# A change to a kernel

A Trainium2 kernel in raw Bass. Each change is traced through the code before it is run; then its result is given, and at the end why.

## The inputs

From the reference program:

~~~python
D_MODEL = 1024
BATCH = 1
SEQ = 256
DEPTH = 2
N_ATTN = (DEPTH + 1) // 2
N_LRU = DEPTH // 2
N_DENSE = (DEPTH + 1) // 2
N_MOE = DEPTH // 2
N_HEADS = 8
HEAD_DIM = D_MODEL // N_HEADS // 2
V_DIM = 2 * HEAD_DIM
Q_BLOCK = 128
SCALE = HEAD_DIM ** -0.5
NEG_INF = -1e30
NUM_BUCKETS = 32
MAX_EXACT = NUM_BUCKETS // 2
MAX_DISTANCE = 128
D_RNN = 1280
N_LRU_BLOCKS = 10
LRU_BLOCK = D_RNN // N_LRU_BLOCKS
CONV_WIDTH = 4
LRU_C = 8.0
D_FF = 2816
N_EXPERTS = 8
TOP_K = 2
D_FF_EXPERT = 3584
NORM_EPS = 1e-6
SUBLN_EPS = 1e-5
kernel_name = "hybrid_diffattn_rglru_moe"
~~~

The reference program's inputs, by name, type and shape:

~~~text
x: float32 [1, 256, 1024]
norm_mix: float32 [2, 1024]
norm_ffn: float32 [2, 1024]
norm_final: float32 [1024]
rel_bias: float32 [32, 8]
attn_w_qkv: float32 [1, 1024, 3072]
attn_w_o: float32 [1, 1024, 1024]
attn_lambda_q1: float32 [1, 64]
attn_lambda_k1: float32 [1, 64]
attn_lambda_q2: float32 [1, 64]
attn_lambda_k2: float32 [1, 64]
attn_subln: float32 [1, 128]
lru_w_in: float32 [1, 1024, 2560]
lru_conv_w: float32 [1, 4, 1280]
lru_conv_b: float32 [1, 1280]
lru_gate_a_w: float32 [1, 10, 128, 128]
lru_gate_a_b: float32 [1, 1280]
lru_gate_x_w: float32 [1, 10, 128, 128]
lru_gate_x_b: float32 [1, 1280]
lru_lambda: float32 [1, 1280]
lru_w_out: float32 [1, 1280, 1024]
ffn_w_gate: float32 [1, 1024, 2816]
ffn_w_up: float32 [1, 1024, 2816]
ffn_w_down: float32 [1, 2816, 1024]
moe_router: float32 [1, 1024, 8]
moe_w_gate: float32 [1, 8, 1024, 3584]
moe_w_up: float32 [1, 8, 1024, 3584]
moe_w_down: float32 [1, 8, 3584, 1024]
~~~

## The kernel

This version passes the check below. Parts that the changes do not touch are left out, as marked.

~~~python
import math
from contextlib import ExitStack
import numpy as np
import concourse.bass as bass
from concourse import mybir
F32 = mybir.dt.float32
F32R = mybir.dt.float32r
BF16 = mybir.dt.bfloat16
I32 = mybir.dt.int32
ALU = mybir.AluOpType
ACT = mybir.ActivationFunctionType
AX_X = mybir.AxisListType.X
P = 128
# ... lines 14 to 19 left out
def build_trunk(nc, x, norm_mix, norm_ffn, norm_final, rel_bias, w_qkv, w_o, lq1, lk1, lq2, lk2, subln,
                w_in, conv_w, conv_b, ga_w, ga_b, gx_w, gx_b, lam_p, w_out,
                f_gate, f_up, f_down, router, m_gate, m_up, m_down, out):
    _, S, D = x.shape
    NB = S // P
# ... lines 25 to 32 left out
    RB = R // P
    FF = f_gate.shape[2]
    E = m_gate.shape[1]
# ... lines 36 to 39 left out
    EC = len(WIDTHS)
    FC = FF // CW
    XP = 3
# ... lines 43 to 83 left out
    COUNT = [w // 256 for w in WIDTHS]
# ... lines 85 to 127 left out
    x_rows = nc.dram_tensor("x_rows", [S + P, D], F32).ap()
    with ExitStack() as ctx:
        def sb(name, shape, dt=F32):
            return ctx.enter_context(nc.sbuf_tensor(name, shape, dt))
        def sem(name):
            return ctx.enter_context(nc.semaphore(name))
# ... lines 134 to 136 left out
        xres = sb("xres", [P, NB, D])
        hn = sb("hn", [P, NB, D])
        gain = sb("gain", [P, D])
# ... lines 140 to 142 left out
        work = sb("work", [P, 10760])
        ident = sb("ident", [P, P])
# ... lines 145 to 148 left out
        small = sb("small", [P, 466])
        neg_lam = small[:, 0:1]
        ss = small[:, 2:4]
        rstd = small[:, 4:6]
        nt = small[:, 6:8]
        lam_e = small[:, 10:12]
        ntmp = small[:, 12:14]
        sd = small[:, 8:10]
# ... lines 157 to 164 left out
        warm = small[:, 370:375]
# ... lines 166 to 182 left out
        ss4 = small[:, 426:430].rearrange("p (b h) -> p b h", b=NB)
# ... lines 184 to 187 left out
        slot_cur = small[:, 382:384]
# ... lines 189 to 191 left out
        add_rows = small[:, 387:388].bitcast(I32)
# ... lines 193 to 213 left out
        wga = work[:, 7680:8960].rearrange("p (n e) -> p n e", n=RB)
        wgx = work[:, 8960:10240].rearrange("p (n e) -> p n e", n=RB)
        hs = work[:, 7680:10240].rearrange("p (n t) -> p n t", n=RB)
        xb = work[:, 10240:10240 + 2 * 259].rearrange("p (n t) -> p n t", n=2)
        xc = hn[:, 0, :].rearrange("p (j n t) -> p j n t", j=2, n=2)
        ig = hn[:, 1, 512:1024].rearrange("p (n t) -> p n t", n=2)
        root_row = hn[:, 1, 0:S]
        yT_hi = split[:, 0:2560].rearrange("p (n t) -> p n t", n=RB)
        yT_lo = split[:, 2560:5120].rearrange("p (n t) -> p n t", n=RB)
        act_e = work[:, 0:WIDE]
        xtf = work[:, 0:2048] .rearrange("p (c t) -> p c t", c=KC)
        rt_b = [work[:, 2048 + 16 * k:2064 + 16 * k].rearrange("p (b e) -> p b e", b=NB) for k in range(12)]
        H_PARTS = ((0, slice(0, 1024)), (1, slice(0, 512)), (1, slice(512, 1024)))
        y_hi = split[:, 4096:5120]
        y_lo = split[:, 5120:6144]
        onehot = split[:, 6144:6400].rearrange("p (b s) -> p b s", b=NB)
        onehotT = split[:, 6400:6656]
        eT_hi = [split[:, 2048 * k:2048 * k + 1024].rearrange("p (s t) -> p s t", s=8) for k in range(2)]
        eT_lo = [split[:, 2048 * k + 1024:2048 * k + 2048].rearrange("p (s t) -> p s t", s=8) for k in range(2)]
        fetched = work[:, 8704:9728]
        row_squares = work[:, 8704:9728]
        pair = work[:, 2240:2368].rearrange("p (b e f) -> p b e f", b=NB, e=E)
        above = work[:, 2368:2496].rearrange("p (b e f) -> p b e f", b=NB, e=E)
        bound = work[:, 2496:2560].rearrange("p (e f) -> p e f", e=E)
# ... lines 238 to 243 stand in the diff
            return x_ring[:, s, :] if s < XR else w_ring[:, s - XR, :]
        def head_cols(w, m):
            return w.rearrange("p (c n) -> p c n", c=KC)[:, :, P * m:P * m + P]
        sel16 = sb("sel16", [P, NB, E], BF16)
        ps = ctx.enter_context(nc.psum_tensor("ps", [P, 8, 512], F32))
        GB, UB, TB, D0 = 0, 2, 4, 6
# ... lines 250 to 260 left out
        in_small, in_gain, in_lru, in_rel, rel_out = (sem("in_small"), sem("in_gain"),
# ... lines 262 to 264 left out
        x_ready, sq_ready, var_ready, root_ready, hn_ready = (sem("x_ready"), sem("sq_ready"), sem("var_ready"),
                                                              sem("root_ready"), sem("hn_ready"))
# ... lines 267 to 276 left out
        cur_ok = sem("cur_ok")
# ... lines 278 to 284 left out
        oh_ok, oht_ps, oht_ok = sem("oh_ok"), sem("oht_ps"), sem("oht_ok")
        gat_ps, gat_hi, gat_lo = sem("gat_ps"), sem("gat_hi"), sem("gat_lo")
        es_ok, ea_ok, et_ps, eh_ok, el_ok = sem("es_ok"), sem("ea_ok"), sem("et_ps"), sem("eh_ok"), sem("el_ok")
        ys_hi, ys_lo, sc_ps, sc_ok, out_done = sem("ys_hi"), sem("ys_lo"), sem("sc_ps"), sem("sc_ok"), sem("out_done")
        member_ok, slot_ps, slot_ok, ys_ok = sem("member_ok"), sem("slot_ps"), sem("slot_ok"), sem("ys_ok")
        slot_link, col_ok, y_done = sem("slot_link"), sem("col_ok"), sem("y_done")
# ... lines 291 to 296 stand in the diff
        sroot_ps, sroot_ok = sem("sroot_ps"), sem("sroot_ok")
        root_ps, gate_raw, ixs_ok = sem("root_ps"), sem("gate_raw"), sem("ixs_ok")
        in_w0, w0_hi, w0_lo, rel_scaled = sem("in_w0"), sem("w0_hi"), sem("w0_lo"), sem("rel_scaled")
        in_g, g_ps, gcol_ok, rw_ok = sem("in_g"), sem("g_ps"), sem("gcol_ok"), sem("rw_ok")
        sum_ps, rstd_ok, hcol_lo = sem("sum_ps"), sem("rstd_ok"), sem("hcol_lo")
        INIT = 32
        block = ctx.enter_context(nc.Block())
        @block.sync
        def _(sp):
            for b in range(NB):
                sp.dma_start(xres[:, b, :], x[0, b * P:(b + 1) * P, :]).then_inc(in_x[b], 16)
            def load(n, src, uses=0):
                if n >= WR:
                    sp.wait_ge(lo_ready, uses * PASS + (n - land_back(n) + 1))
                dst = land(n)[:, 0:src.shape[1] * src.shape[2]]
                sp.dma_start(dst.rearrange("p (c n) -> p c n", c=src.shape[1]), src).then_inc(landed[land_slot(n)], 16)
            for part in range(2):
                sp.dma_start(land(0)[:, 1024 * part:1024 * part + 1024].rearrange("p (c n) -> p c n", c=4),
# ... lines 315 to 317 left out
            for n in range(WR, P_MOE):
                if n == P_IN - 3:
                    sp.wait_ge(on_ready, 4)
                    sp.dma_start(gain[:, :], norm_ffn[1:2, :].to_broadcast([P, D])).then_inc(in_gain, 16)
                    sp.dma_start(wga, ga_w[0].rearrange("n d e -> d n e")).then_inc(in_lru, 16)
                    sp.dma_start(wgx, gx_w[0].rearrange("n d e -> d n e")).then_inc(in_lru, 16)
                load(n, static[n])
            sp.wait_ge(y_ok, 4)
# ... lines 326 to 333 stand in the diff
                with nc.sync.Fori(E, total) as p:
                    e = nc.sync.value_load(small[0:1, bass.ds(p + (312 - E), 1)].bitcast(I32), min_val=0,
# ... lines 336 to 348 stand in the diff
            nc.gpsimd.memset(tri[:, :], 0.0).then_inc(pool_link, 1)
            pool.wait_ge(pool_link, 2)
            nc.gpsimd.affine_select(out=ident[:, :], in_=ident[:, :], compare_op=ALU.not_equal, fill=1.0,
                                    base=0, pattern=[[-1, P]], channel_multiplier=1).then_inc(consts, 1)
            with nc.allow_non_contiguous_dma(reason="small parameters"):
# ... lines 354 to 363 left out
                buckets = [bucket_of(n, BUCKETS, BUCKETS // 2, 128) for n in range(S)]
                single = BUCKETS // 2
                nc.gpsimd.tensor_copy(rel_row[:, P - 1:P - 1 + single], relT[:, 0:single])
                for k in range(single, BUCKETS):
                    n0, n1 = P - 1 + buckets.index(k), P - 1 + S - buckets[::-1].index(k)
                    ins = nc.gpsimd.tensor_copy(rel_row[:, n0:n1], relT[:, k:k + 1].to_broadcast([HEADS, n1 - n0]))
# ... lines 370 to 372 left out
                for k, a in enumerate((lq1, lk1, lq2, lk2)):
                    pool.dma_start(lamv[:, k, :], a[0:1, :].to_broadcast([P, HD])).then_inc(in_small, 16)
                pool.dma_start(rw[:, :, :], router[0].rearrange("(c p) e -> p c e", p=P)).then_inc(in_small, 16)
            pool.wait_ge(rel_out, 16)
            skew = bass.AP(rel_scratch.tensor, 0, [[1, P], [3 * P, HEADS], [1, S]])
# ... lines 378 to 384 left out
                           allow_small_or_imprecise_dtypes=True).then_inc(late_consts, 1)
            for b in range(NB):
                nc.gpsimd.iota(member[:, b, 0:1], pattern=[[1, 1]], base=1 + P * b, channel_multiplier=1,
# ... lines 388 to 393 stand in the diff
            pool.wait_ge(ix_ok, RB // 2)
            pool.wait_ge(sqt_ok, 2)
            nc.gpsimd.tensor_tensor(ix[:, RB // 2:RB, :], ix[:, RB // 2:RB, :], hs[:, RB // 2:RB, :],
                                    ALU.mult).then_inc(ixs_ok, 1)
            pool.wait_ge(in_gain, 16)
            for k, (b, o) in enumerate(H_PARTS):
                pool.wait_ge(x_ready, 10 + k)
                nc.gpsimd.tensor_tensor(hn[:, b, o], xres[:, b, o], gain[:, o], ALU.mult).then_inc(xg_ok, 1)
            pool.dma_start(x_rows[0:S, :].rearrange("(b p) n -> p b n", p=P), xres[:, :, :]).then_inc(rows_in_x, 16)
            pool.dma_start(x_rows[S:S + P, :], xres[:, 0, :]).then_inc(rows_in_x, 16)
# ... lines 404 to 409 stand in the diff
                nc.gpsimd.indirect_dma_start(out=fetched, out_offset=None, in_=h_rows[:, :],
                                             in_offset=bass.IndirectOffsetOnAxis(ap=fetch_rows, axis=0),
                                             ).then_inc(rows_in_h, 16)
            def add_back(p):
                pool.wait_ge(ys_ok, p)
                pool.wait_ge(cur_ok, p)
                pool.wait_ge(rows_in_x, p * 16 + (INIT - 16))
                nc.gpsimd.sem_inc(pool_go, 1)
                nc.gpsimd.indirect_dma_start(out=x_rows[:, :],
                                             out_offset=bass.IndirectOffsetOnAxis(ap=add_rows, axis=0),
                                             in_=y_rows, in_offset=None, compute_op=ALU.add).then_inc(rows_in_x, 16)
            pool.wait_ge(rows_in_h, INIT)
            fetch(0)
            pool.wait_ge(route_ok, 1)
            pool.wait_ge(last_ok, 1)
            last = nc.gpsimd.value_load(last_pass.bitcast(I32), min_val=E - 1, max_val=E + XP - 1)
            with nc.gpsimd.Fori(1, last) as p:
# ... lines 427 to 437 stand in the diff
            done = [0]
            def copy(out, in_):
                return nc.scalar.activation(out, in_, ACT.Copy)
# ... lines 441 to 448 left out
            def square_sums(t):
                if t:
                    nc.scalar.activation(warm[:, t:t + 1], nt[:, 0:1], ACT.Sqrt)
                else:
                    act.wait_ge(consts, 1)
                    nc.scalar.activation(warm[:, 0:1], ident[:, 0:1], ACT.Sqrt)
                for b in range(NB):
                    square_sum(t, b)
            def square_sum(t, b):
# ... lines 458 to 461 left out
                if (t, b) == (3, 1):
                    act.wait_ge(sq_ready, 2 * t + 1)
                nc.scalar.activation(row_squares if t == 3 else hn[:, b, :], xres[:, b, :], ACT.Square,
                                     accum_out=ss[:, b:b + 1]).then_inc(sq_ready, 1)
            def xt_gain(g, chunks, banks, count):
                for c in chunks:
                    act.wait_ge(xt_ps, count + c + 1)
                    o = 256 * (c // len(banks))
                    nc.scalar.activation(xt_hi[:, c, :], ps[:, banks[c % len(banks)], o:o + 256], ACT.Copy,
                                         scale=gcol[:, g + c:g + c + 1]).then_inc(xt_hi_ok, 1)
            def root(t):
                act.wait_ge(var_ready, t + 1)
                nc.scalar.activation(sd, nt, ACT.Sqrt).then_inc(root_ready, 1)
            def xt_sub(count, banks, c0):
                for j, b in enumerate(banks):
                    act.wait_ge(xt_ps, count + j + 1)
                    nc.scalar.activation(xt_hi[:, c0 + 2 * j:c0 + 2 * j + 2, :].rearrange("p c t -> p (c t)"), ps[:, b, :],
                                         ACT.Copy, scale=sub_col).then_inc(xt_hi_ok, 1)
            def exps(h):
                act.wait_ge(masked, 4 * (h + 1))
                for c in range(2):
                    for b in range(2):
                        seg = ex[:, h % 2, c, 256 * (1 - b):256 + 128 * (1 - b)]
                        k = 2 * c + b
                        nc.scalar.activation(seg, seg, ACT.Exp, bias=mx[:, h % 2, k:k + 1], scale=-1.0,
                                             accum_out=es[:, h % 2, k:k + 1]).then_inc(exp_done, 1)
# ... lines 488 to 490 left out
            def o_square(j):
                act.wait_ge(o_done, 2 * j + 2)
                nc.scalar.activation(o_sq[:, 4 * (j % 2):4 * (j % 2) + 4, :].rearrange("p n e -> p (n e)"),
                                     ps[:, O_BANKS[j], :], ACT.Square).then_inc(osq_ok, 1)
# ... lines 495 to 501 left out
            def head_root(k):
                act.wait_ge(ovar, k + 1)
                nc.scalar.activation(oss[:, 1, 8 * k:8 * k + 8], oss[:, 0, 8 * k:8 * k + 8],
                                     ACT.Sqrt).then_inc(oroot, 1)
# ... lines 506 to 546 left out
            nc.scalar.activation(lt[:, 1, :], lt[:, 0, :], ACT.Exp, scale=-1.0).then_inc(de_ok, 1)
# ... lines 548 to 586 left out
            for i in range(FC + 1):
                last = i == FC
# ... lines 589 to 596 left out
                for b in range(NB):
                    cols = 256 if last else CW
                    nc.scalar.activation(act_f[:, b, 0:cols], ps[:, b, 0:cols], ACT.Silu,
                                         scale=rstd[:, b:b + 1]).then_inc(fs, 1)
# ... lines 601 to 611 left out
            def recurrence_gates(j):
# ... lines 613 to 625 left out
                for m in range(2):
                    b = 2 * j + m
                    nc.scalar.activation(rt[:, b, :], ra[:, b, :], ACT.Tanh,
                                         scale=decay[:, b:b + 1]).then_inc(t_ok, 1)
# ... lines 630 to 636 left out
            for g in range(2):
                n0, n1 = g * RB // 2, (g + 1) * RB // 2
                nc.scalar.activation(hs[:, n0:n1, :], rt[:, n0:n1, :], ACT.Sqrt, scale=-1.0).then_inc(sqt_ok, 1)
            hi_upto(P_IN + RB - 1)
            for b in range(RB):
                nc.scalar.activation(ra[:, b, :], ra[:, b, :], ACT.Exp, scale=decay2[:, b:b + 1]).then_inc(a_ok, 1)
# ... lines 643 to 670 left out
            copy(xtf[:, 0:4, P:S], ps[:, 6, :].rearrange("p (c t) -> p c t", c=4)).then_inc(xtf_a, 1)
            act.wait_ge(xt_ps, 31)
            copy(xtf[:, 4:6, P:S], ps[:, 7, 0:256].rearrange("p (c t) -> p c t", c=2)).then_inc(xtf_a, 1)
# ... lines 674 to 684 left out
            def full_row(b):
                act.wait_ge(gat_ps, 4)
                nc.scalar.activation(hn[:, b, :], hn[:, b, :], ACT.Copy, scale=rstd[:, b:b + 1]).then_inc(hn_ready, 1)
            def expert(p, final=False):
# ... lines 689 to 698 left out
                def eT_split_hi(i):
                    act.wait_ge(et_ps, p * EC + (i + 1))
                    n = WIDTHS[i] // P
                    copy(eT_hi[i % 2][:, 0:n, :].rearrange("p s t -> p (s t)"),
                         ps[:, TB:TB + n // 4, :].rearrange("p a n -> p (a n)")).then_inc(eh_ok, 1)
                def silu(i):
# ... lines 705 to 710 left out
                    nc.scalar.activation(act_e[:, 0:n], ps[:, GB:GB + n // 512, :].rearrange("p a n -> p (a n)"),
                                         ACT.Silu, scale=slot_root if isinstance(p, int) else 1.0).then_inc(es_ok, 1)
                hi_run(0, 3)
                if not isinstance(p, int):
                    act.wait_ge(piece_used, p * PASS + P_MOE)
                    act.wait_ge(cur_ok, p)
                    act.wait_ge(rows_in_x, p * 16 + (INIT - 16))
                    nc.scalar.activation(y_rows, ps[:, D0:D0 + 2, :].rearrange("p a n -> p (a n)"), ACT.Copy,
                                         scale=slot_cur[:, 1:2]).then_inc(ys_ok, 1)
# ... lines 720 to 725 left out
                hi_run(8, 11)
                silu(1)
                hi_run(12, 12)
# ... lines 729 to 734 stand in the diff
                silu(3)
                eT_split_hi(2)
                hi_run(34, 34)
# ... lines 738 to 740 left out
                if not final:
# ... lines 742 to 747 left out
            act.wait_ge(route_ok, 1)
            act.wait_ge(last_ok, 1)
            last = nc.scalar.value_load(last_pass.bitcast(I32), min_val=E - 1, max_val=E + XP - 1)
# ... lines 751 to 783 stand in the diff
            done = [0]
            V = nc.vector
            def link(ins):
# ... lines 787 to 789 left out
            def lo_upto(n):
                while done[0] <= n:
                    k = done[0]
                    dve.wait_ge(hi_ready, k + 1)
                    V.tensor_tensor(w_lo[:, half_slot(k), :], land(k), w_hi[:, half_slot(k), :].bitcast(F32),
                                    ALU.subtract).then_inc(lo_ready, 1)
                    done[0] += 1
            def rsqrt(out, var, root_of, tmp, last=None):
                link(V.reciprocal(out, root_of))
                link(V.scalar_tensor_tensor(tmp, out, -0.5, out, ALU.mult, ALU.mult))
                link(V.tensor_tensor(tmp, tmp, var, ALU.mult))
                if last is None:
                    link(V.scalar_tensor_tensor(out, tmp, 1.5, out, ALU.add, ALU.mult))
                else:
                    V.scalar_tensor_tensor(out, tmp, 1.5, out, ALU.add, ALU.mult).then_inc(rstd_ok, 1)
                    dve.wait_ge(rstd_ok, last)
            def variance(t):
                dve.wait_ge(sq_ready, 2 * t + 2)
                V.tensor_scalar(nt, ss, 1.0 / D, 1e-6, ALU.mult, ALU.add).then_inc(var_ready, 1)
            def inverse_root(t):
                dve.wait_ge(var_ready, t + 1)
                dve.wait_ge(root_ready, t + 1)
                rsqrt(rstd, nt, sd, ntmp, t + 1)
            def norm(t, gains):
                variance(t)
                inverse_root(t)
                dve.wait_ge(in_gain, 16 * gains)
                for b in range(NB):
                    V.scalar_tensor_tensor(hn[:, b, :], xres[:, b, :], rstd[:, b:b + 1], gain[:, :],
                                           ALU.mult, ALU.mult).then_inc(hn_ready, 1)
            def xt_gain(g, chunks, banks, count):
                for c in chunks:
                    dve.wait_ge(xt_hi_ok, count + c + 1)
                    o = 256 * (c // len(banks))
                    V.scalar_tensor_tensor(xt_lo[:, c, :], ps[:, banks[c % len(banks)], o:o + 256],
                                           gcol[:, g + c:g + c + 1], xt_hi[:, c, :].bitcast(F32),
                                           ALU.mult, ALU.subtract).then_inc(xt_lo_ok, 1)
            def xt_sub(count, banks, c0):
                for j, b in enumerate(banks):
                    dve.wait_ge(xt_hi_ok, count + j + 1)
                    chunks = slice(c0 + 2 * j, c0 + 2 * j + 2)
                    V.scalar_tensor_tensor(xt_lo[:, chunks, :].rearrange("p c t -> p (c t)"), ps[:, b, :], sub_col,
                                           xt_hi[:, chunks, :].rearrange("p c t -> p (c t)").bitcast(F32),
                                           ALU.mult, ALU.subtract).then_inc(xt_lo_ok, 1)
            def mask(h):
# ... lines 835 to 839 left out
                for c in range(2):
                    for b in range(2):
                        n0, n1 = 256 * (1 - b), 256 + 128 * (1 - b)
                        k = 2 * c + b
                        V.tensor_tensor_reduce(out=ex[:, h % 2, c, n0:n1], in0=ps[:, 4 + c, n0:n1],
                                               in1=bias[:, h, P * (b + 1) - 1::-1], scale=-SCALE, scalar=3e38, op0=ALU.add,
                                               op1=ALU.min, accum_out=mx[:, h % 2, k:k + 1]).then_inc(masked, 1)
            def mix(h):
# ... lines 848 to 852 left out
                V.scalar_tensor_tensor(e[:, 0, 256:384], e[:, 1, 256:384], m[:, 0:1], e[:, 0, 256:384],
                                       ALU.mult, ALU.add).then_inc(probs, 1)
# ... lines 855 to 860 left out
            def head_norm(k):
# ... lines 862 to 871 left out
                V.tensor_scalar(st(0), st(0), 1e-5, None, ALU.add).then_inc(ovar, 1)
# ... lines 873 to 880 left out
            def add_to_x(bank, b, half):
                xs = xres[:, b, 512 * half:512 * half + 512]
                V.tensor_tensor(xs, xs, ps[:, bank, :], ALU.add).then_inc(x_ready, 1)
            def second_lo(m):
                dve.wait_ge(hi_ready if m else w1_hi, 1 + m)
                V.tensor_tensor(head_cols(w_lo[:, half_slot(1), :], m), head_cols(land(1), m),
                                head_cols(w_hi[:, half_slot(1), :].bitcast(F32), m),
                                ALU.subtract).then_inc(lo_ready if m else w1_lo, 1)
            def first_lo(part):
                o = slice(1024 * part, 1024 * part + 1024)
                dve.wait_ge(hi_ready if part else w0_hi, 1)
                V.tensor_tensor(w_lo[:, half_slot(0), o], land(0)[:, o], w_hi[:, half_slot(0), o].bitcast(F32),
                                ALU.subtract).then_inc(lo_ready if part else w0_lo, 1)
# ... lines 894 to 896 left out
            dve.wait_ge(sq_ready, 2)
            V.tensor_scalar(nt, ss, 1.0 / D, 1e-6, ALU.mult, ALU.add).then_inc(var_ready, 1)
            dve.wait_ge(var_ready, 1)
            dve.wait_ge(root_ready, 1)
            rsqrt(rstd, nt, sd, ntmp, 1)
            V.tensor_scalar(hn[:, 0, :], xres[:, 0, :], rstd[:, 0:1], None, ALU.mult).then_inc(hn_ready, 1)
            V.tensor_scalar(hn[:, 1, :], xres[:, 1, :], rstd[:, 1:2], None, ALU.mult).then_inc(hn_b1, 1)
# ... lines 904 to 999 left out
            for i in range(FC + 1):
                last = i == FC
# ... lines 1002 to 1171 left out
            for j, b in enumerate((M0, M1)):
                dve.wait_ge(gat_hi, j + 1)
                V.tensor_tensor(xt_lo[:, 4 * j:4 * j + 4, 0:P], ps[:, b, :].rearrange("p (c t) -> p c t", c=4),
                                xt_hi[:, 4 * j:4 * j + 4, 0:P].bitcast(F32), ALU.subtract).then_inc(gat_lo, 1)
# ... lines 1176 to 1178 left out
            V.tensor_copy(slot_root, ps[:, D0 + 1, 0:1]).then_inc(sroot_ok, 1)
# ... lines 1180 to 1183 left out
            V.tensor_tensor(diff, diff, rstd.unsqueeze(2), ALU.mult).then_inc(gexp_in, 1)
# ... lines 1185 to 1195 left out
            def pass_count():
                link(V.tensor_tensor_scan(ranks, rt_b[9][:, 0, :], counts, 0.0, ALU.mult, ALU.add))
                V.tensor_scalar(last_pass.bitcast(I32), ranks[0:1, E - 1:E], float(E - 1), None, ALU.add).then_inc(last_ok, 1)
# ... lines 1199 to 1214 left out
            def expert(p, final=False):
                first = isinstance(p, int)
                def lo(j):
# ... lines 1218 to 1221 left out
                    V.tensor_tensor(w_lo[:, half_slot(n), :], land(n), w_hi[:, half_slot(n), :].bitcast(F32),
                                    ALU.subtract).then_inc(lo_ready, 1)
# ... lines 1224 to 1226 left out
                def eT_split_lo(i):
                    dve.wait_ge(eh_ok, p * EC + (i + 1))
                    n = WIDTHS[i] // P
                    V.tensor_tensor(eT_lo[i % 2][:, 0:n, :].rearrange("p s t -> p (s t)"),
                                    ps[:, TB:TB + n // 4, :].rearrange("p a n -> p (a n)"),
                                    eT_hi[i % 2][:, 0:n, :].rearrange("p s t -> p (s t)").bitcast(F32),
                                    ALU.subtract).then_inc(el_ok, 1)
# ... lines 1234 to 1243 left out
                def slots_in(bank, count):
# ... lines 1245 to 1247 left out
                    V.scalar_tensor_tensor(slot_next[:, 0:1], ps[:, bank, 0:1], -1.0, spare, ALU.add,
                                           ALU.add).then_inc(slot_link, 1)
# ... lines 1250 to 1258 left out
                if first:
                    slots_in(D0, p + 1)
                lo_run(9, 9)
                if not first:
                    dve.wait_ge(ys_ok, p)
                    dve.wait_ge(rows_in_x, p * 16 + INIT)
                V.tensor_copy(slot_cur, slot_next)
                V.tensor_copy(add_rows, slot_next[:, 0:1]).then_inc(cur_ok, 1)
                if not final:
                    V.tensor_copy(member[:, :, 1:2], combs[:, :, bass.ds(p + 1, 1)]).then_inc(member_ok, 1)
                    V.tensor_copy(g_cur.unsqueeze(2), slots[:, :, bass.ds(p + 1, 1)]).then_inc(col_ok, 1)
                    dve.wait_ge(col_ok, p + 1)
                    for b in range(NB):
                        V.tensor_scalar(onehot[:, b, :], iota_s[:, :], g_cur[:, b:b + 1], None,
                                        ALU.is_equal).then_inc(oh_ok, 1)
                lo_run(10, 12)
                eT_split_lo(0)
# ... lines 1276 to 1285 stand in the diff
                lo_run(18, 19)
                if first:
                    further_pass(0)
# ... lines 1289 to 1305 left out
                if not final:
                    for j, b in enumerate((GB + 1, UB + 1)):
                        dve.wait_ge(gat_hi, p * 2 + (2 + j + 1))
                        V.tensor_tensor(xt_lo[:, 4 * j:4 * j + 4, 0:P], ps[:, b, :].rearrange("p (c t) -> p c t", c=4),
                                        xt_hi[:, 4 * j:4 * j + 4, 0:P].bitcast(F32), ALU.subtract).then_inc(gat_lo, 1)
# ... lines 1311 to 1313 left out
            dve.wait_ge(last_ok, 1)
            last = V.value_load(last_pass.bitcast(I32), min_val=E - 1, max_val=E + XP - 1)
            with V.Fori(1, last) as p:
# ... lines 1317 to 1342 stand in the diff
            def mm3(acc, xh, xl, wh, wl, start, stop, weights_stay=False):
                terms = ((xh, wh), (xl, wh), (xh, wl))
                for k, (a, b) in enumerate(terms):
                    stationary, moving = (b, a) if weights_stay else (a, b)
                    ins = T.matmul(acc, stationary, moving, start=start and k == 0, stop=stop and k == 2)
# ... lines 1348 to 1382 left out
            def down_bank(n, bank, k, ah, al, subs, last):
# ... lines 1384 to 1388 left out
                ins.then_inc(piece_used if last else sum_ps, 1)
# ... lines 1390 to 1407 left out
            def keep_warm(bank, n):
                for _ in range(n):
                    T.matmul(ps[:, bank, :], xt_hi[:, 0, 0:P], xt_hi[:, 0:2, :], start=True, stop=True)
# ... lines 1411 to 1427 left out
            def values(h):
# ... lines 1429 to 1433 left out
                T.matmul(ps[:, bank, o + P:o + 2 * P], a[:, 128:256], v[:, 1, e], start=False, stop=True).then_inc(o_done, 1)
# ... lines 1435 to 1438 left out
            T.transpose(ps[:, 6, 0:4 * KC + 1], g_rows, ident[0:4 * KC + 1, 0:4 * KC + 1]).then_inc(g_ps, 1)
            for _ in range(8):
                T.matmul(ps[:, 0, 0:P], ident[:, :], ident[:, :], start=True, stop=True)
            for b in range(NB):
                pe.wait_ge(hn_b1 if b else hn_ready, 1)
# ... lines 1444 to 1552 left out
            for i in range(FC + 1):
                last = i == FC
# ... lines 1555 to 1599 left out
            pe.wait_ge(rstd_ok, 3)
# ... lines 1601 to 1644 left out
            last = (RB - 2, RB - 1)
# ... lines 1646 to 1660 left out
            down_bank(P_MOE - 1, 5, 3, yT_hi, yT_lo, last, True)
# ... lines 1662 to 1665 left out
            keep_warm(1, 2)
# ... lines 1667 to 1669 left out
            keep_warm(0, 6)
            pe.wait_ge(late_consts, 7)
            pe.wait_ge(sel_ok, 1)
            T.matmul(ps[:, POS, 0:E], tri[:, :], sel16[:, 0, :], start=True, stop=True)
            T.matmul(ps[:, POS, E:2 * E], ones[:, :], sel16[:, 0, :], start=True, stop=False)
            T.matmul(ps[:, POS, E:2 * E], tri[:, :], sel16[:, 1, :], start=False, stop=True)
            T.matmul(ps[:, POS, 2 * E:3 * E], ones[:, :], sel16[:, 0, :], start=True, stop=False)
            T.matmul(ps[:, POS, 2 * E:3 * E], ones[:, :], sel16[:, 1, :], start=False, stop=True).then_inc(pos_ps, 1)
            keep_warm(0, 3)
            def gather(bank, j):
                for m in range(4):
                    c = 4 * j + m
                    for b in range(NB):
# ... lines 1683 to 1695 stand in the diff
                                   start=b == 0, stop=b == NB - 1)
                ins.then_inc(slot_ps, 1)
            pe.wait_ge(xg_ok, 3)
            pe.wait_ge(oh_ok, 2)
# ... lines 1700 to 1702 left out
            def expert(p, final=False):
# ... lines 1704 to 1747 left out
                def down_last(q, half):
# ... lines 1749 to 1751 left out
                    last = q == COUNT[EC - 1] - 1
# ... lines 1753 to 1755 left out
                    if last:
                        ins.then_inc(y_done, 1)
                def turn_e(i):
                    pe.wait_ge(ea_ok, p * EC + (i + 1))
                    for m in range(WIDTHS[i] // P):
                        ins = T.transpose(ps[:, TB + m // 4, P * (m % 4):P * (m % 4) + P], act_e[:, P * m:P * m + P],
                                          ident[:, :])
# ... lines 1763 to 1766 left out
                if first:
                    pe.wait_ge(rstd_ok, 4)
                    for b in range(NB):
                        ins = T.matmul(ps[:, D0 + 1, 0:1], onehot[:, b, :].bitcast(F32), rstd[:, b:b + 1],
# ... lines 1771 to 1775 left out
                if first:
                    pe.wait_ge(member_ok, 1)
                    slot_tokens(D0)
                turn_e(0)
                columns("up", 1, UB)
                pe.wait_ge(el_ok, p * EC + 1)
                if first:
                    pe.wait_ge(slot_link, 3)
# ... lines 1784 to 1802 stand in the diff
                pe.wait_ge(el_ok, p * EC + 2)
                down_e(1, 0, COUNT[1])
                pe.wait_ge(es_ok, p * EC + 3)
# ... lines 1806 to 1810 left out
                turn_e(3)
                if final:
                    down_e(2, 2, COUNT[2])
# ... lines 1814 to 1820 stand in the diff
                for j, bank in enumerate((GB + 1, UB + 1)):
                    for m in range(4):
                        c = 4 * j + m
                        ins = T.transpose(ps[:, bank, P * m:P * m + P], fetched[:, P * c:P * c + P], ident[:, :])
# ... lines 1825 to 1828 left out
            expert(0)
            pe.wait_ge(route_ok, 1)
            pe.wait_ge(last_ok, 1)
            last = T.value_load(last_pass.bitcast(I32), min_val=E - 1, max_val=E + XP - 1)
# ... lines 1833 to 1840 stand in the diff
        "ffn_w_up", "ffn_w_down", "moe_router", "moe_w_gate", "moe_w_up", "moe_w_down"]
def kernel(**inputs):
    import numpy as _np
    import concourse.bacc as _bacc
# ... lines 1845 to 1856 left out
~~~

## The check

Each version is built for the chip and then run in the instruction-level simulator with its race detector on. The run must end, and the outputs must be finite and agree with the reference within bounds. A version can fail by a data race, a semaphore race, a deadlock, NaN or inf, wrong values, a read of memory that it has not written, or a refusal by the build. The simulator fills memory that was never written with NaN and refuses most reads of bytes that still belong to an earlier tile. The race detector takes semaphore waits and drains, with what follows from them, as order. Queue order serves between TensorE's matmuls and transposes, except in the row-tile case below; on another engine it does not order a compute instruction's write after an earlier compute instruction's read, whatever the distance. It also counts as data races, when nothing orders them, two engines on one PSUM bank and 32-partition quadrant, reads included; two matmuls from different row tiles of one tiling mode into one bank and quadrant; and two Pool instructions in which different Q7 cores both read or both write the same 16 partitions, the cores being counted from each operand's start partition. A wait on an engine's compute instruction covers its earlier compute instructions. Most reads of SBUF or PSUM bytes last written under another tensor's name are refused, padding included.

## Change 1, to the kernel above

~~~diff
--- before.py
+++ after.py
@@ -238,6 +238,8 @@
         slot_root = small[:, 388:389]
         squares = work[:, 0:2048].rearrange("p (b n) -> p b n", b=NB)
         y_rows = work[:, 9728:10752]
+        z_rows = work[:, 8704:9728]
+        power = small[:, 464:466]
         x_ring = work[:, 2560:2560 + XR * PIECE].rearrange("p (k n) -> p k n", k=XR)
         def land(n):
             s = land_slot(n)
@@ -291,6 +293,8 @@
         last_ok = sem("last_ok")
         rows_in_h, rows_in_x, x_back = sem("rows_in_h"), sem("rows_in_x"), sem("x_back")
         pool_go = sem("pool_go")
+        row_link, rows_ok, rows_out, rows_slot = sem("row_link"), sem("rows_ok"), sem("rows_out"), sem("rows_slot")
+        z_ok, in_final = sem("z_ok"), sem("in_final")
         xg_ok, out_ok = sem("xg_ok"), sem("out_ok")
         hn_b1 = sem("hn_b1")
         w1_hi, w1_lo = sem("w1_hi"), sem("w1_lo")
@@ -326,8 +330,6 @@
             with nc.sync.Fori(0, E) as p:
                 for j, src in enumerate(expert_pieces(p)):
                     load(P_MOE + j, src, uses=p)
-            sp.wait_ge(hn_ready, 3)
-            sp.dma_start(gain[:, :], norm_final.rearrange("(a n) -> a n", a=1).to_broadcast([P, D])).then_inc(in_gain, 16)
             sp.wait_ge(route_ok, 1)
             total = nc.sync.value_load(passes.bitcast(I32), min_val=E, max_val=E + XP)
             with nc.sync.If(total > E):
@@ -336,13 +338,11 @@
                                            max_val=E - 1)
                     for j, src in enumerate(expert_pieces(e)):
                         load(P_MOE + j, src, uses=p)
-            sp.wait_ge(rows_in_x, total * 16 + (INIT - 16))
-            sp.dma_start(xres[:, :, :], x_rows[0:S, :].rearrange("(b p) n -> p b n", p=P)).then_inc(x_back, 16)
-            for half in range(2):
-                o = slice(512 * half, 512 * half + 512)
-                sp.wait_ge(hn_ready, 4 + half)
-                sp.dma_start(out[0, P:S, o], hn[:, 1, o]).then_inc(out_done, 16)
-            sp.wait_ge(out_done, 16 * 2 * NB)
+            for b in range(NB):
+                sp.wait_ge(rows_ok, b + 1)
+                sp.dma_start(out[0, P * b:P * b + P, :], hn[:, b, :]).then_inc(rows_out, 16)
+            sp.wait_ge(rows_out, 16 * NB)
+            sp.wait_ge(out_done, 16)
         @block.gpsimd
         def _(pool):
             nc.gpsimd.memset(ident[:, :], 0.0).then_inc(pool_link, 1)
@@ -388,6 +388,7 @@
                                allow_small_or_imprecise_dtypes=True).then_inc(late_consts, 1)
             nc.gpsimd.iota(spare_row, pattern=[[1, 1]], base=1 + S, channel_multiplier=1,
                            allow_small_or_imprecise_dtypes=True).then_inc(late_consts, 1)
+            nc.gpsimd.memset(power, -0.5).then_inc(row_link, 1)
             for j in range(RB // 2):
                 pool.wait_ge(ri_ok, 2 * j + 2)
                 nc.gpsimd.tensor_tensor(ix[:, 2 * j:2 * j + 2, :], ig, xc[:, j % 2], ALU.mult).then_inc(ix_ok, 1)
@@ -404,6 +405,7 @@
             pool.wait_ge(hn_ready, 3)
             pool.dma_start(h_rows[0:S, :].rearrange("(b p) n -> p b n", p=P), hn[:, :, :]).then_inc(rows_in_h, 16)
             pool.dma_start(h_rows[S:S + P, :], hn[:, 0, :]).then_inc(rows_in_h, 16)
+            pool.dma_start(gain[:, :], norm_final.rearrange("(a n) -> a n", a=1).to_broadcast([P, D])).then_inc(in_final, 16)
             def fetch(p):
                 pool.wait_ge(slot_ok, p + 2)
                 nc.gpsimd.sem_inc(pool_go, 1)
@@ -427,11 +429,30 @@
                 add_back(p)
                 fetch(p)
             add_back(last)
-            pool.wait_ge(in_gain, 32)
-            for half in range(2):
-                o = slice(512 * half, 512 * half + 512)
-                pool.wait_ge(sc_ok, 1 + 2 * half)
-                nc.gpsimd.tensor_tensor(hn[:, 0, o], xres[:, 0, o], gain[:, o], ALU.mult).then_inc(xg_ok, 1)
+            pool.wait_ge(cur_ok, last + 1)
+            pool.wait_ge(rows_in_x, last * 16 + INIT)
+            nc.gpsimd.sem_inc(pool_go, 1)
+            nc.gpsimd.indirect_dma_start(out=y_rows, out_offset=None, in_=x_rows[:, :],
+                                         in_offset=bass.IndirectOffsetOnAxis(ap=add_rows, axis=0),
+                                         ).then_inc(rows_slot, 16)
+            pool.dma_start(xres[:, :, :], x_rows[0:S, :].rearrange("(b p) n -> p b n", p=P)).then_inc(x_back, 16)
+            pool.wait_ge(sq_ready, 2 * 4 + 2)
+            nc.gpsimd.tensor_scalar(nt, ss, 1.0 / D, 1e-6, ALU.mult, ALU.add).then_inc(row_link, 1)
+            pool.wait_ge(row_link, 2)
+            nc.gpsimd.tensor_tensor(rstd, nt, power, ALU.pow).then_inc(row_link, 1)
+            pool.wait_ge(row_link, 3)
+            pool.wait_ge(in_final, 16)
+            for b in range(NB):
+                nc.gpsimd.tensor_tensor(hn[:, b, :], xres[:, b, :], gain[:, :], ALU.mult).then_inc(row_link, 1)
+                pool.wait_ge(row_link, 4 + b)
+                nc.gpsimd.tensor_scalar(hn[:, b, :], hn[:, b, :], rstd[:, b:b + 1], None, ALU.mult).then_inc(rows_ok, 1)
+            pool.wait_ge(z_ok, 1)
+            nc.gpsimd.tensor_tensor(z_rows[:, 0:512], z_rows[:, 0:512], gain[:, 0:512], ALU.mult).then_inc(xg_ok, 1)
+            pool.wait_ge(rows_out, 16 * NB)
+            pool.wait_ge(out_ok, 2)
+            nc.gpsimd.indirect_dma_start(out=out[0], out_offset=bass.IndirectOffsetOnAxis(ap=add_rows, axis=0),
+                                         in_=z_rows, in_offset=None, bounds_check=S - 1,
+                                         oob_is_err=False).then_inc(out_done, 16)
         @block.scalar
         def _(act):
             links = [0]
@@ -729,6 +750,11 @@
                 eT_split_hi(0)
                 hi_run(13, 21)
                 silu(2)
+                if final:
+                    for b in range(NB):
+                        act.wait_ge(x_back, 16)
+                        nc.scalar.activation(hn[:, b, :], xres[:, b, :], ACT.Square,
+                                             accum_out=ss[:, b:b + 1]).then_inc(sq_ready, 1)
                 hi_run(22, 22)
                 eT_split_hi(1)
                 hi_run(23, 33)
@@ -751,33 +777,17 @@
             with nc.scalar.Fori(1, last) as p:
                 expert(p)
             expert(last, True)
-            nc.scalar.activation(warm[:, 4:5], nt[:, 0:1], ACT.Sqrt)
-            act.wait_ge(cur_ok, last + 1)
-            def y_high_rows(half):
-                act.wait_ge(y_done, half + 1)
-                nc.scalar.activation(y_hi[:, 512 * half:512 * half + 512], ps[:, D0 + half, :], ACT.Copy,
-                                     scale=slot_cur[:, 1:2]).then_inc(ys_hi, 1)
-            def out_squares(half, b):
-                o = slice(512 * half, 512 * half + 512)
-                act.wait_ge(sc_ok, NB * half + b + 1)
-                nc.scalar.activation(squares[:, b, o], xres[:, b, o], ACT.Square, scale=D ** -0.5,
-                                     accum_out=ss4[:, b, half:half + 1]).then_inc(sq_ready, 1)
-            y_high_rows(0)
-            out_squares(0, 0)
-            y_high_rows(1)
-            out_squares(0, 1)
-            out_squares(1, 0)
-            out_squares(1, 1)
-            root(4)
-            act.wait_ge(rstd_ok, 5)
+            nc.scalar.activation(warm[:, 4:5], ident[:, 0:1], ACT.Sqrt)
             for half in range(2):
                 o = slice(512 * half, 512 * half + 512)
-                act.wait_ge(xg_ok, 4 + half)
-                nc.scalar.activation(hn[:, 0, o], hn[:, 0, o], ACT.Copy, scale=rstd[:, 0:1]).then_inc(out_ok, 1)
-            for half in range(2):
-                o = slice(512 * half, 512 * half + 512)
-                act.wait_ge(out_ok, half + 1)
-                act.dma_start(out[0, 0:P, o], hn[:, 0, o]).then_inc(out_done, 16)
+                act.wait_ge(z_ok, half + 1)
+                nc.scalar.activation(squares[:, 0, o], z_rows[:, o], ACT.Square, scale=D ** -0.5,
+                                     accum_out=ss4[:, 0, half:half + 1]).then_inc(sq_ready, 1)
+            act.wait_ge(var_ready, 5)
+            nc.scalar.activation(sd[:, 0:1], nt[:, 0:1], ACT.Sqrt).then_inc(root_ready, 1)
+            act.wait_ge(rstd_ok, 5)
+            act.wait_ge(xg_ok, 4)
+            nc.scalar.activation(z_rows[:, 0:512], z_rows[:, 0:512], ACT.Copy, scale=rstd[:, 0:1]).then_inc(out_ok, 1)
         @block.vector
         def _(dve):
             links = [0]
@@ -1276,10 +1286,7 @@
                 lo_run(13, 14)
                 gated(1)
                 lo_run(15, 17)
-                if final:
-                    dve.wait_ge(oht_ps, 1)
-                    V.tensor_copy(onehotT, ps[:, TB, 0:S]).then_inc(oht_ok, 1)
-                else:
+                if not final:
                     slots_in(TB, p + 2)
                 if first:
                     pass_count()
@@ -1317,26 +1324,22 @@
                 expert(p)
             expert(last, True)
             dve.wait_ge(cur_ok, last + 1)
+            dve.wait_ge(rows_slot, 16)
             for half in range(2):
                 o = slice(512 * half, 512 * half + 512)
-                dve.wait_ge(ys_hi, half + 1)
-                V.scalar_tensor_tensor(y_lo[:, o], ps[:, D0 + half, :], slot_cur[:, 1:2], y_hi[:, o].bitcast(F32),
-                                       ALU.mult, ALU.subtract).then_inc(ys_lo, 1)
-                if half == 0:
-                    dve.wait_ge(x_back, 16)
-                for b in range(NB):
-                    dve.wait_ge(sc_ps, NB * half + b + 1)
-                    V.tensor_tensor(xres[:, b, o], xres[:, b, o], ps[:, NB * half + b, :], ALU.add).then_inc(sc_ok, 1)
+                dve.wait_ge(y_done, half + 1)
+                V.scalar_tensor_tensor(z_rows[:, o], ps[:, D0 + half, :], slot_cur[:, 1:2], y_rows[:, o],
+                                       ALU.mult, ALU.add).then_inc(z_ok, 1)
             dve.wait_ge(sq_ready, 2 * 4 + 4)
-            V.scalar_tensor_tensor(nt.unsqueeze(2), ss4[:, :, 0:1], 1e-6, ss4[:, :, 1:2], ALU.add,
-                                   ALU.add).then_inc(var_ready, 1)
-            inverse_root(4)
-            dve.wait_ge(in_gain, 32)
-            dve.wait_ge(hn_ready, 3)
-            for half in range(2):
-                o = slice(512 * half, 512 * half + 512)
-                V.scalar_tensor_tensor(hn[:, 1, o], xres[:, 1, o], rstd[:, 1:2], gain[:, o],
-                                       ALU.mult, ALU.mult).then_inc(hn_ready, 1)
+            dve.wait_ge(row_link, 3)
+            dve.wait_ge(rows_ok, NB)
+            V.scalar_tensor_tensor(nt[:, 0:1], ss4[:, 0, 0:1], 1e-6, ss4[:, 0, 1:2], ALU.add, ALU.add).then_inc(var_ready, 1)
+            dve.wait_ge(var_ready, 5)
+            dve.wait_ge(root_ready, 5)
+            rsqrt(rstd[:, 0:1], nt[:, 0:1], sd[:, 0:1], ntmp[:, 0:1], 5)
+            dve.wait_ge(in_final, 16)
+            V.scalar_tensor_tensor(z_rows[:, 512:1024], z_rows[:, 512:1024], rstd[:, 0:1], gain[:, 512:1024],
+                                   ALU.mult, ALU.mult).then_inc(out_ok, 1)
         @block.tensor
         def _(pe):
             T = nc.tensor
@@ -1683,13 +1686,6 @@
                         ins = T.matmul(ps[:, bank, P * m:P * m + P], hn[:, b, P * c:P * c + P],
                                        onehot[:, b, :].bitcast(F32), start=b == 0, stop=b == NB - 1)
                 ins.then_inc(gat_ps, 2)
-            def scatter(half):
-                o = slice(512 * half, 512 * half + 512)
-                pe.wait_ge(ys_lo, half + 1)
-                for b in range(NB):
-                    T.matmul(ps[:, NB * half + b, :], onehotT[:, P * b:P * b + P], y_hi[:, o], start=True, stop=False)
-                    T.matmul(ps[:, NB * half + b, :], onehotT[:, P * b:P * b + P], y_lo[:, o], start=False,
-                             stop=True).then_inc(sc_ps, 1)
             def slot_tokens(bank):
                 for b in range(NB):
                     ins = T.matmul(ps[:, bank, 0:2], onehot[:, b, :].bitcast(F32), member[:, b, :],
@@ -1784,19 +1780,13 @@
                 else:
                     pe.wait_ge(ys_ok, p)
                 down_e(0, 0, COUNT[0])
-                if final:
-                    for b in range(NB):
-                        ins = T.transpose(ps[:, TB, P * b:P * b + P], onehot[:, b, :].bitcast(F32), ident[:, :])
-                    ins.then_inc(oht_ps, 1)
-                else:
+                if not final:
                     pe.wait_ge(member_ok, p + 2)
                     pe.wait_ge(oh_ok, p * 2 + 4)
                     slot_tokens(TB)
                 pe.wait_ge(es_ok, p * EC + 2)
                 columns("gate", 2, GB)
-                if final:
-                    pe.wait_ge(oht_ok, 1)
-                else:
+                if not final:
                     pe.wait_ge(slot_ok, p + 2)
                 turn_e(1)
                 columns("up", 2, UB)
@@ -1814,7 +1804,6 @@
                     pe.wait_ge(el_ok, p * EC + 4)
                     for q, half in ((0, 0), (1, 0), (0, 1), (2, 0), (1, 1), (3, 0), (2, 1)):
                         down_last(q, half)
-                    scatter(0)
                     down_last(3, 1)
                     return
                 pe.wait_ge(rows_in_h, p * 16 + (INIT + 16))
@@ -1833,8 +1822,6 @@
             with T.Fori(1, last) as p:
                 expert(p)
             expert(last, True)
-            keep_warm(TB + 1, 5)
-            scatter(1)
 _INS = ["x", "norm_mix", "norm_ffn", "norm_final", "rel_bias", "attn_w_qkv", "attn_w_o", "attn_lambda_q1",
         "attn_lambda_k1", "attn_lambda_q2", "attn_lambda_k2", "attn_subln", "lru_w_in", "lru_conv_w", "lru_conv_b",
         "lru_gate_a_w", "lru_gate_a_b", "lru_gate_x_w", "lru_gate_x_b", "lru_lambda", "lru_w_out", "ffn_w_gate",
~~~

### Trace

1. The diff, in order:
 - New views: `z_rows = work[:, 8704:9728]` (the bytes of `fetched`) and `power = small[:, 464:466]`.
 - New semaphores: `row_link`, `rows_ok`, `rows_out`, `rows_slot`, `z_ok`, `in_final`.
 - Sync: drops the final `gain` load and the `xres` reload. It now stores `out` from `hn` after `rows_ok`.
 - Pool: memset of `power`; final `gain` load; a gather of `x_rows` by `add_rows` into `y_rows`; the reload of `xres`; norm arithmetic on `nt`, `rstd`, `hn`; a multiply of `z_rows[:, 0:512]`; an indirect scatter into `out`.
 - ACT: two squares of `xres` inside the final pass, then squares of `z_rows`, a root and a scaling of half 0.
 - DVE: the onehotT copy goes; `z_rows` comes from `ps[:, D0 + half]` and `y_rows`; variance and root for column 0; scaling of half 1.
 - PE: `scatter`, the onehot transposes and the warm-up go.

2. Spaces. `power` ends at column 466, the width of `small`, so it is in bounds. Other users of columns 464 and 465 would be in the left-out lines; nothing printed names them. `z_rows` ends where `y_rows` starts, at 9728.

3. The gather. The initial two DMAs bring `rows_in_x` to 32, and `add_back(1)` to `add_back(last)` add 16 each, so `pool.wait_ge(rows_in_x, last * 16 + INIT)` needs all of them. That also ends the DMA read of `y_rows` before the gather overwrites it. `add_rows` is rewritten in the final pass and signalled by `cur_ok`, count last + 1, which Pool waits for. Spare slots give rows S to S+127, inside `x_rows` and written by the second initial DMA. The bytes and indices are sound.

4. Does the reload of `xres` collide with an older reader? The DMA stores from `xres` are in `rows_in_x`. The Pool multiplies are in `xg_ok` 3, which PE waits for before pass 0. Pool depends on PE's later work through `slot_ok`. No gap there.

5. Could ACT's new `act.wait_ge(x_back, 16)` close a cycle? The reload needs `cur_ok` last + 1, which DVE issues after `lo_run(9, 9)`, `ys_ok` and `rows_in_x`. ACT has already issued `ys_ok` and `hi_run(8, 11)` by then. Pool needs nothing later from ACT before issuing the DMA. No cycle.

6. Counts of `sq_ready`. Four norms give 8, the two new squares give 10, and the two halves of `z_rows` give 12. Pool waits for `2 * 4 + 2` = 10, DVE for `2 * 4 + 4` = 12. They match.

7. Pool norm. `row_link` reads 1 after the memset, 2 after the variance and 3 after the power; then 4 and 5 after the two products. Each dependent instruction has its wait: 2, 3, 4 + b. `hn` was written by ACT's squares, and sq_ready 10 orders Pool's overwrite. Earlier DVE users of `nt` and `rstd` are behind `cur_ok`. The `gain` overwrite follows `hn_ready` 3, whose `full_row` waited for `gat_ps` 4, issued after PE's `xg_ok` 3 wait. `in_final` has one increment of 16. The operands are all SBUF, so the Trainium skill's ban on Pool touching PSUM is not met; the skill does not say whether Pool has the power operation.

8. PSUM and PE. Removing the `oht_ok` wait leaves bank TB. `turn_e(1)` still comes after `pe.wait_ge(el_ok, p * EC + 1)`, so both readers of the first transpose are finished. D0 is read by DVE after `y_done`, half + 1. The second half uses D0 + 1, a different bank, so a matmul still filling it does not collide with the read of D0.

9. Writes of `z_rows`. DVE waits for `rows_slot` 16 and `y_done`, then increments `z_ok` for half 0 (to 1) and half 1 (to 2). The old `fetched` readers on PE precede this through `y_done`.

10. Who touches `z_rows[:, 0:512]` after `z_ok` reaches 1? ACT with half = 0 does `act.wait_ge(z_ok, half + 1)` and reads it in `nc.scalar.activation(squares[:, 0, o], z_rows[:, o], ACT.Square, ...)`. Pool does `pool.wait_ge(z_ok, 1)` and then `nc.gpsimd.tensor_tensor(z_rows[:, 0:512], z_rows[:, 0:512], gain[:, 0:512], ALU.mult)`, writing the same 512 columns in place.

11. Does another wait order that pair? Pool's preceding waits are `sq_ready` 10, `row_link` up to 5 and `in_final` 16. The half-0 square raises `sq_ready` to 11, which Pool never waits for. `rows_ok` is Pool's own signal. In the other direction, ACT waits for `xg_ok` 4 only after both squares and the root. So the ACT read and the Pool write both start from `z_ok` 1 with no edge between them. If the write overtakes the read, the sum of squares holds gained values. The Trainium skill's overview states that engines run in parallel and need a semaphore between them. The suspicion stands as a race.

12. Half 1 for comparison: DVE writes `z_rows[:, 512:1024]` in place after `sq_ready` 12 and `rstd_ok` 5, so ACT's read of half 1 is finished. ACT's own in-place scaling of half 0 follows `rstd_ok` 5, which DVE reaches after `sq_ready` 12, and `xg_ok` 4, which orders Pool. Only Pool's multiply lacks the cover.

13. DVE's small columns: `dve.wait_ge(row_link, 3)` and `dve.wait_ge(rows_ok, NB)` end Pool's reads of `nt` and `rstd` before column 0 is overwritten. ACT's root follows `var_ready` 5, and `rsqrt` brings `rstd_ok` to 5.

14. The scatter waits for `rows_out` 32, so the plain stores of `out` have landed, and for `out_ok` 2, one from ACT and one from DVE. `bounds_check=S - 1` drops the spare rows. Sync waits for `out_done` 16. The output accesses are ordered.

15. Weighing: no count leads to a stop, and the new gather and scatter are covered. The missing edge of step 11 exists in every run, since detection follows waits rather than timing. Wrong values would be its possible consequence on some schedules. The legality of the power operation and the left-out use of columns 464 and 465 remain smaller risks. The forecast is a data race on `z_rows[:, 0:512]` between ACT's square and Pool's multiply.

Verdict before the run: it fails with a data race (chance of passing: 5 in 100).

### Result

The version failed with a data race.

~~~text
RaceCondition: Single-core race (core 0)
WRITE(work) without proper synchronization with prior op READ(work) which is Activation instruction #677, but this WRITE is only synchronized with Activation instructions through #675.
Prior Instruction I-2194 : ACT Activation wait:S[z_ok]>=1 out=[dt.float32@work_set:[[10760, 128], [1, 512]], dt.float32@small_set+426:[[466, 128], [1, 1]]] in=[dt.float32@work_set+8704:[[10760, 128], [1, 512]], 0, 0.03125, 0] func=ActivationFunctionType.Square  update:S[sq_ready]++1
Current Instruction I-942 :  PL TensorTensor wait:S[z_ok]>=1 out=[dt.float32@work_set+8704:[[10760, 128], [1, 512]]] in=[dt.float32@work_set+8704:[[10760, 128], [1, 512]], dt.float32@gain_set:[[1024, 128], [1, 512]]] op=AluOpType.mult  update:S[xg_ok]++1
~~~

## Trying a fix

Step 11 found it: the Activation Square I-2194 reads work columns 8704 to 9215 and Pool's TensorTensor I-942 overwrites them, each waiting only for z_ok 1. The repair makes Pool wait for that square's own increment, sq_ready 11.

~~~diff
--- before.py
+++ after.py
@@ -448,4 +448,5 @@
                 nc.gpsimd.tensor_scalar(hn[:, b, :], hn[:, b, :], rstd[:, b:b + 1], None, ALU.mult).then_inc(rows_ok, 1)
             pool.wait_ge(z_ok, 1)
+            pool.wait_ge(sq_ready, 2 * 4 + 3)
             nc.gpsimd.tensor_tensor(z_rows[:, 0:512], z_rows[:, 0:512], gain[:, 0:512], ALU.mult).then_inc(xg_ok, 1)
             pool.wait_ge(rows_out, 16 * NB)
~~~

The count runs 8, then 10 from the xres squares, 11 from half 0 and 12 from half 1, all on ACT, so 11 ends the half-0 read. ACT needs xg_ok 4 only after both squares, so no cycle forms. Left are later instructions the first race hid: the in-place scalings, DVE's root on column 0 and the indirect scatter with its bounds check. Their printed waits look complete, so a pass is likely. Chance of passing: 88 in 100.

The patched version passed the check.

The pass confirms the cure: `sq_ready` 11 comes from the half-0 Square, so Pool's write now follows its read. The square's own increment is not the only one that would serve: `var_ready` 5, which DVE raises after `sq_ready` 12, also follows the read. The wait adds only that order and gives up the overlap of the two. The cause's "each waiting only for z_ok 1" fits the waits printed on the two instructions; Pool had also passed `sq_ready` 10, which is too low. No further place needs mending; the patched version was not run on a chip.

## Why change 1 failed

The deciding rule is a write after another engine's read with no wait between; it comes from the stated check. Before the change, ACT squared `xres` and Pool multiplied from `xres` into `hn[:, 0, o]`. Both engines only read the shared source, so it stayed intact.

The Trainium skill's overview of the architecture calls unsynchronised access to shared memory a real hazard. On a chip the sum of squares could take gained values, giving a wrong `rstd` (not run).

The trace in hindsight. Steps 10 and 11 decided it, and both hold. Recounted: 8 + 2 + 2 gives 12 for `sq_ready`, `row_link` ends at 5, and `rows_out` reaches 32. DVE's wait for `sq_ready` 12 is unchanged by the new wait. Steps 4, 6, 7 and 8 rest partly on left-out lines (earlier norms, the `gat_ps` and `xg_ok` order, the TB readers). The pass of the patched version settles for the simulator the doubts on the power operation, `small` columns 464 and 465, and the gather and scatter, since all of these stand in it unchanged.

To carry over. When a multiply that used to go into a separate buffer becomes in-place, list every other engine that still reads the source, whatever released it, and require that the write be ordered after each of those reads, by a wait on the reader's own increment or on one that follows from it.
